# A change to a kernel

A Trainium2 kernel in raw Bass for eight cores. Each change is traced through the code before it is run; then its result is given, and at the end why.

## The inputs

From the reference program:

~~~python
D_MODEL = 1024
BATCH = 8
SEQ = 2048
DEPTH = 2
DEC_BATCH = 128
DEC_SEQ = 4
PAST_LEN = 16384
D_PLE = 256
EPS = 1e-6
A_GROUPS = 4
D_A = D_MODEL // 2
A_CH = D_A // A_GROUPS
CHUNK = 128
D_B = D_MODEL // 2
CONV_W = 3
C_GROUPS = 4
D_C = D_MODEL // 2
C_CH = D_C // C_GROUPS
POOL_WINDOWS = (2, 4, 8, 16)
MAX_WIN = 16
N_BRANCH = 3
SPLITS = (D_A, 2 * D_A, 2 * D_A + D_B, 2 * D_A + 2 * D_B, 2 * D_A + 3 * D_B, 2 * D_A + 3 * D_B + D_C)
D_IN_TOTAL = 2 * D_A + 3 * D_B + D_C + N_BRANCH * D_MODEL
D_FF = 2816
def setup_inputs(seed: int = 0) -> dict:
    key = jax.random.key(seed)
    ks = iter(jax.random.split(key, 48))
    def nrm(shape, scale):
        return jax.random.normal(next(ks), shape, jnp.float32) * scale
    def gain(shape):
        return 1.0 + nrm(shape, 0.05)
    L = DEPTH
    return {
        'x_prompt': nrm((BATCH, SEQ, D_MODEL), 1.0),
        'x_sample': nrm((DEC_BATCH, DEC_SEQ, D_MODEL), 1.0),
        'state_conv': nrm((L, DEC_BATCH, CONV_W - 1, D_B), 1.0),
        'state_pool': nrm((L, DEC_BATCH, MAX_WIN - 1, D_C), 1.0),
        'p_prompt': nrm((L, BATCH, SEQ, D_PLE), 1.0),
        'p_sample': nrm((L, DEC_BATCH, DEC_SEQ, D_PLE), 1.0),
        'g_ffn1': gain((L, D_MODEL)),
        'w_ffn1_up': nrm((L, D_MODEL, 2 * D_FF), D_MODEL ** -0.5),
        'w_ffn1_down': nrm((L, D_FF, D_MODEL), D_FF ** -0.5),
        'g_mix': gain((L, D_MODEL)),
        'w_in': nrm((L, D_MODEL, D_IN_TOTAL), D_MODEL ** -0.5),
        'a_ln_g': gain((L, D_A)),
        'a_ln_b': nrm((L, D_A), 0.02),
        'a_ws': nrm((L, A_GROUPS, CHUNK, CHUNK), 0.5 * CHUNK ** -0.5),
        'a_bs': 1.0 + nrm((L, A_GROUPS, CHUNK), 0.1),
        'a_out': nrm((L, D_A, D_MODEL), D_A ** -0.5),
        'b_conv': nrm((L, CONV_W, D_B), CONV_W ** -0.5),
        'b_out': nrm((L, D_B, D_MODEL), D_B ** -0.5),
        'c_w': nrm((L, C_GROUPS, C_CH, C_CH), C_CH ** -0.5),
        'c_scale': 1.0 + nrm((L, D_C), 0.1),
        'c_out': nrm((L, D_C, D_MODEL), D_C ** -0.5),
        'w_o': nrm((L, D_MODEL, D_MODEL), D_MODEL ** -0.5),
        'g_ffn2': gain((L, D_MODEL)),
        'w_ffn2_up': nrm((L, D_MODEL, 2 * D_FF), D_MODEL ** -0.5),
        'w_ffn2_down': nrm((L, D_FF, D_MODEL), D_FF ** -0.5),
        'g_ple': gain((L, D_MODEL)),
        'w_ple_gate': nrm((L, D_MODEL, D_MODEL), D_MODEL ** -0.5),
        'w_ple_proj': nrm((L, D_PLE, D_MODEL), D_PLE ** -0.5),
        'g_final': gain((D_MODEL,)),
    }
~~~

## The kernel

This version passes the check below. Parts that the changes do not touch are left out, as marked.

~~~python
import numpy as np
from contextlib import ExitStack
import concourse.bass as bass
import concourse.mybir as mybir
from concourse.bass_utils import run_bass_kernel_spmd
F32 = mybir.dt.float32
BF16 = mybir.dt.bfloat16
AF = mybir.ActivationFunctionType
ALU = mybir.AluOpType
L = 2
D = 1024
DFF = 2816
NF = DFF // 128
DIN = 6144
EPS = 1e-6
NUNIT = 20
UNIT = 1024
NTA = 3
NV = 56
TT = 1088
HEAD = 4
TAIL = 3
LAGS = {"down": (0, 1), "wo": (0, 2), "ple": (1, 2)}
APPLIES = {"down": 8, "wo": 2, "ple": 2, "up": 4, "u": 8, "xc": 8}
G_FFN1, G_MIX, G_FFN2, G_PLE, C_SCALE, B_CONV, LN_G, LN_B = 0, 8, 16, 24, 32, 36, 48, 52
MERGED = [4, 5, 6, 7, 16, 17, 18, 19]
BRANCHES = (1, 2, 0)
BRANCH_ROW = (0, 8, 12)
RSTDX_ENDS = [(4, 8), (3, 6, 9)]
GROUPS = [[(0, 512), (512, 512)], [(0, 384), (384, 384), (768, 320)]]
PARTS = [[[("p", 0, 512)]] * 2, [[("p", 0, 384)]] * 2 + [[("p", 0, 256), ("s", 256, 64)]]]
BLOCKS = [[[0, 1, 2, 3], [4, 5, 6, 7]], [[0, 1, 2], [3, 4, 5], [6, 7, 8]]]
NBLK = [8, 9]
def group_of(t, i):
    return next(g for g, b in enumerate(BLOCKS[t]) if i in b)
def block(i):
    return i * 128, (64 if i == 8 else 128)
class Tally:
    def __init__(self):
        self.sems, self.value, self.after, self.make = {}, {}, {}, None
    def restart(self):
        self.value = {}
    def sem(self, name):
        if name not in self.sems:
            self.sems[name] = self.make(name)
        return self.sems[name]
    def tick(self, name, *key, by=1):
        self.value[name] = self.value.get(name, 0) + by
        self.after[name, key] = self.value[name]
        return self.sem(name), by
    def land(self, name, *key):
        return self.tick(name, *key, by=16)
    def done(self, name, *key):
        return self.sem(name), self.after.get((name, key), 1)
class Ring:
    def __init__(self):
        self.turn, self.held, self.at = 0, {}, {}
    def take(self, among, key, freed_by):
        i = among[self.turn % len(among)]
        self.turn += 1
        self.at[key] = (i, self.held.get(i))
        self.held[i] = freed_by
class CountingWalk:
    def matmul(self, *a, **k):
        return self
# ... lines 66 to 68 left out
    def __init__(self, e):
        self.e, self.seen = e, {}
    def wait_ge(self, sem, n):
        if self.seen.get(sem.num, 0) < n:
            self.seen[sem.num] = n
            self.e.wait_ge(sem, n)
def build_nc():
    nc = bass.Bass("TRN2", target_bir_lowering=False)
    def din(name, shape):
        return nc.dram_tensor(name, list(shape), F32, kind="ExternalInput").ap()
    def dout(name, shape):
        return nc.dram_tensor(name, list(shape), F32, kind="ExternalOutput").ap()
# ... lines 81 to 98 left out
    T = Tally()
    tick, land, done = T.tick, T.land, T.done
    banks_ring, ringA, ringB, ringX, ringR = Ring(), Ring(), Ring(), Ring(), Ring()
# ... lines 102 to 104 left out
        def ffn(w):
            for f in range(NF):
                slabs["up", t, l, w, f] = [(w_up[w][l, :, o + f * 128:o + (f + 1) * 128], 8, 128) for o in (0, DFF)]
            for d in range(8):
                slabs["down", t, l, w, d] = [(w_dn[w][l, a * 128:b * 128, d * 128:(d + 1) * 128], b - a, 128)
                                             for a, b in ((0, 8), (8, 16), (16, NF))]
        def by_chunk(name, src, o, n):
            for j in range(n):
                slabs[name, t, l, j] = [(src[l, :, o + j * 128:o + (j + 1) * 128], 8, 128)]
# ... lines 114 to 141 left out
    def send():
        while len(sent) < len(parts):
            n = len(sent)
            if n >= NUNIT and parts[n - NUNIT][0] not in last_use:
                return
            sent.append(parts[n])
            steps.append(("load", parts[n], last_use[parts[n - NUNIT][0]] if n >= NUNIT else None))
    def free_slab(key, event):
        last_use[key] = event
        send()
    def schedule():
        squares, sums, applies, jobs = [], [], [], []
        age = [0]
        def add(*step):
            steps.append(step)
        def item(*step):
            steps.append(step)
            age[0] += 1
            while squares and squares[0][0] <= age[0]:
                add("sq", *squares.pop(0)[1])
            while sums and sums[0][0] <= age[0]:
                stat()
            for _ in range(min(len(applies), APPLIES.get(step[0], 0))):
                add("apply", *applies.pop(0))
            if jobs:
                for job in jobs.pop(0):
                    run_job(*job)
        def stat():
            t, n, d, g = sums.pop(0)[1]
            while any(entry[1] == (t, n, d, g) for entry in squares):
                add("sq", *squares.pop(0)[1])
            add("stat", t, n, d, g)
            if d == 7 and n == 8:
                add("rstdf", t, g)
            elif d == 7:
                scale(t, n, g)
        def scale(t, n, g):
            ringR.take(range(2), (t, n, g), ("apply", t, n, g, 7))
            add("rstd", t, n, g)
            for c in range(8):
                applies.append((t, n, g, c))
        def need(t, n, g):
            while any(entry[1][:2] == (t, n) and entry[1][3] == g for entry in sums):
                stat()
            while (t, n, g, 7) in applies:
                add("apply", *applies.pop(0))
        def after_x(kind, t, n, d, g):
            sq_lag, sum_lag = LAGS[kind]
            sums.append((age[0] + sum_lag, (t, n, d, g)))
            if sq_lag:
                squares.append((age[0] + sq_lag, (t, n, d, g)))
            else:
                add("sq", t, n, d, g)
        def bank(key, freed_by):
            banks_ring.take(free_banks, key, freed_by)
        def run_job(what, *k):
            if what == "xsq":
                ringX.take(range(3), ("xsq",) + k, ("xsq",) + k)
                add("xsq", *k)
            elif what == "h":
                ringX.take(range(3), ("hb",) + k, ("htr",) + k)
                bank(("htr",) + k, ("hev",) + k)
                add("h", *k)
            elif what == "x":
                bank(("xtr",) + k + (0,), ("xcpa",) + k)
                bank(("xtr",) + k + (1,), ("xcpd",) + k)
                add("x", *k)
            elif what == "y":
                t, i = k
                si = stage_turn[0] % 2
                stage_turn[0] += 1
                bank(("ytr", t, i, 0), ("ycp", t, i, 0))
                bank(("ytr", t, i, 1), ("ycp", t, i, 1))
                add("ystore", t, i, si, stage_hold[si])
                stage_hold[si] = (f"yout{si}", t, i)
            elif what == "biases":
                add("setup_mask")
                bank(("wsum", 0), ("biasmat", 0))
                bank(("wsum", 1), ("biasmat", 1))
                bank(("bdsum",), ("biassmat",))
                add("biases")
            else:
                add(what, *k)
        free_banks[:] = range(6)
        add("setup")
        for i in range(4):
            add("xload", 0, i)
        add("gain_rows", 0)
        send()
        for i in range(4, 8):
            add("xload", 0, i)
        add("setup_loads")
        for i in range(4):
            run_job("xsq", 0, i)
        run_job("rstdx", 0, 0, 4)
        for i in range(4):
            run_job("h", 0, i)
        jobs += [[("xsq", 0, 4), ("xsq", 0, 5)], [("xsq", 0, 6), ("xsq", 0, 7), ("rstdx", 0, 4, 8)],
                 [("h", 0, 4), ("h", 0, 5)], [("h", 0, 6), ("h", 0, 7)], [("x", 0, 0)], [("x", 0, 1)], [("biases",)]]
        jobs += [[("x", 0, i)] for i in range(2, 8)]
        for t in range(2):
            G = GROUPS[t]
            ng = len(G)
            grp = range(ng)
            def ffn(l, w, t=t, ng=ng, grp=grp):
                n = 4 * l + 2 * w
                def up(f, g):
                    k = (t, l, w, f, g)
                    bank(("up_g",) + k, ("silu",) + k)
                    bank(("up_u",) + k, ("act",) + k)
                    ringA.take(range(NTA), ("silu",) + k, ("act",) + k)
                    need(t, n, g)
                    item("up", *k)
# ... lines 255 to 272 left out
                p_left = list(range(NBLK[t])) if w == 0 else []
                def down(d, g):
                    k = (t, l, w, d, g)
                    bank(("down",) + k, ("res",) + k)
                    item("down", *k)
                    after_x("down", t, n + 1, d, g)
                    if p_left:
                        i = p_left.pop(0)
                        bank(("ptr", t, l, i), ("pcopy", t, l, i))
                        add("pload", t, l, i)
# ... lines 283 to 291 left out
            def mixer(l, t=t, ng=ng, grp=grp):
                pcs_due = []
                def pc():
                    k = pcs_due.pop(0)
                    bank(("pc",) + k, ("pcs",) + k)
                    add("pc", *k)
# ... lines 298 to 324 left out
                def sgate():
                    k = sg_due.pop(0)
                    bank(("sg",) + k, ("sgb",) + k)
                    ringB.take(range(2), ("sgb",) + k, ("sgmul",) + k)
                    add("sgate", *k)
# ... lines 330 to 373 left out
                for g in grp:
                    for d in range(8):
# ... lines 376 to 378 left out
                        if g == ng - 1:
                            free_slab(("wo", t, l, d), ("wo", t, l, d, g))
            def ple(l, t=t, ng=ng, grp=grp):
                for g in grp:
                    need(t, 4 * l + 3, g)
# ... lines 384 to 395 left out
            for l in range(L):
                ffn(l, 0)
                mixer(l)
                ffn(l, 1)
                if l == L - 1:
                    assert not jobs
                    if t == 0:
                        add("gain_rows", 1)
                        for i in range(9):
                            add("xload", 1, i)
                        jobs += [[], [], [], [], [], [], [("xsq", 1, 0)], [("xsq", 1, 1)],
                                 [("xsq", 1, 2)], [("rstdx", 1, 0, 3)], [("h", 1, 0)], [("h", 1, 1)], [("h", 1, 2)],
                                 [("xsq", 1, 3)], [("xsq", 1, 4)], [("xsq", 1, 5)],
                                 [("rstdx", 1, 3, 6)], [("h", 1, 3), ("h", 1, 4)], [("h", 1, 5), ("xsq", 1, 6)], [("xsq", 1, 7)],
                                 [("xsq", 1, 8)], [("rstdx", 1, 6, 9)], [("h", 1, 6), ("h", 1, 7)], [("h", 1, 8)],
                                 [("y", 0, 0)], [("y", 0, 1)], [("x", 1, 0)], [("y", 0, 2)]]
                        for i in range(1, 6):
                            jobs += [[("x", 1, i)], [("y", 0, i + 2)]]
                        jobs += [[("x", 1, i)] for i in range(6, 9)]
                    else:
                        jobs += [[]] * 10 + [[("y", 1, i)] for i in range(3)] + [[]] * 5 + [[("y", 1, i)] for i in range(3, 6)]
                ple(l)
            if t == 0:
                bank_at["stat_bank"] = (5, banks_ring.held[5])
                free_banks[:] = range(5)
# ... lines 421 to 426 left out
    with ExitStack() as es:
        def sb(name, shape, dt=F32):
            return es.enter_context(nc.sbuf_tensor("sb_" + name, list(shape), dt))
        xT = sb("xT", [128, 8, TT])
        hT = sb("hT", [128, 8, TT], BF16)
        R = sb("R", [128, 22, TT], BF16)
        pT = sb("pT", [128, 2, TT], BF16)
        units = [sb(f"unit{i}", [128, UNIT], BF16) for i in range(NUNIT)]
        stage = [sb(f"stage{i}", [128, D]) for i in range(2)]
# ... lines 436 to 450 left out
        scr = sb("scr", [128, 1]); epsb = sb("epsb", [128, 1])
# ... lines 452 to 457 left out
        gfin = sb("gfin", [128, D])
# ... lines 459 to 461 left out
        banks = [es.enter_context(nc.psum_tensor(f"bank{i}", [128, 512], F32)) for i in range(8)]
        T.make = lambda name: es.enter_context(nc.semaphore("s_" + name))
# ... lines 464 to 468 left out
        gain_rows = levs[:, :, :].rearrange("p a t -> p (a t)")[:, 0:D]
        lng, lnb = stage[0][0:64, 0:512], stage[0][0:64, 512:1024]
        banks_bf = [b[:, :].bitcast(BF16) for b in banks]
        def slab_views(key):
            return [units[unit_of[key, q]][:, 0:kc * c].rearrange("p (k c) -> p k c", c=c) for q, (_, kc, c) in enumerate(slabs[key])]
        def part_in(key, q):
            return done(f"unit{unit_of[key, q]}", key, q)
        def v_block(i):
            return R[:64, 20, 0:512] if i == 8 else v_rows[:, i * 512:(i + 1) * 512]
        def vcol(l, off, c):
            o = l * NV + off + c
            return vec_sb[:, o:o + 1]
        def gain_col(n, c):
            return vcol(n // 4, (G_FFN1, G_MIX, G_FFN2, G_PLE)[n % 4], c)
        def cols(t, g):
            c0, n = GROUPS[t][g]
            return c0, n, slice(c0, c0 + n)
        def stat_bank(g):
            return banks[7 - g]
        def x_rows(i):
            return R[:, 4 + 2 * i:6 + 2 * i, :].rearrange("p a t -> p (a t)").bitcast(F32)[:block(i)[1], 0:D]
        def square(t, g, d):
            c0, n = GROUPS[t][g]
            if t:
                return R[:, d, c0:c0 + n]
            if g == 0:
                return R[:, d // 2, (d % 2) * 512:(d % 2) * 512 + 512]
            rows = (cinp[:, :] if d < 4 else xcs[:, :, :].rearrange("p a t -> p (a t)")).bitcast(BF16)
            return rows[:, (d % 4) * 512:(d % 4) * 512 + 512]
        def h_rows(key):
            return xcb[xcb_at[key][0]][:, :].bitcast(BF16)[:block(key[2])[1], 0:D]
        def xsrc(t, i):
            return (xs, 64) if i == 8 else (xp[t * 1024 + i * 128:t * 1024 + (i + 1) * 128, :], 128)
        def tensor_program(e):
            w = Waits(e)
            def take(*key):
                b, freed = bank_at[key]
                if freed:
                    w.wait_ge(*done(*freed))
                return banks[b]
            def chain(out, pairs, each=None):
                last = None
                for i, (lt, rh) in enumerate(pairs):
                    if each:
                        w.wait_ge(*done(*each(i)))
                    last = e.matmul(out, lt, rh, start=(i == 0), stop=(i == len(pairs) - 1))
                return last
            def weights(*key):
                for q in range(len(slabs[key])):
                    w.wait_ge(*part_in(key, q))
                return slab_views(key)
            def from_h(t, nn, g, b, wt, cs, m):
                pairs = [(wt[:, kk, 0:m], hT[:, kk, cs]) for kk in range(8)]
                if nn == 0:
                    w.wait_ge(*done("hev", t, BLOCKS[t][g][-1]))
                    return chain(b, pairs)
                return chain(b, pairs, lambda kk: ("apply", t, nn, g, kk))
            for st in steps:
                kind, k = st[0], st[1:]
                if kind == "h":
                    t, i = k
                    _, m = block(i)
                    w.wait_ge(*done("ident"))
                    w.wait_ge(*done("hb", *k))
                    b = banks_bf[bank_at[("htr",) + k][0]]
                    take("htr", *k)
                    src = h_rows(("hb",) + k)
                    for c in range(8):
                        last = e.transpose(b[:, c * 128:c * 128 + m], src[:, c * 128:(c + 1) * 128], ident_bf[:m, :m])
                    last.then_inc(*tick("htr", *k))
                elif kind == "x":
                    t, i = k
# ... lines 541 to 555 left out
                elif kind == "stat":
# ... lines 557 to 559 left out
                    if nn == 8:
                        if d == 7:
                            for i in BLOCKS[t][g]:
                                t0, m = block(i)
                                o = t0 - c0
                                last = chain(stat_bank(g)[:m, i:i + 1], [(square(t, g, c)[:, o:o + m], ones_bf[:, 0:1]) for c in range(8)])
                            last.then_inc(*tick("stat8", t, g))
                        continue
                    if (t, nn, d, g) == (1, 1, 0, 2):
# ... lines 569 to 668 left out
                elif kind == "wo":
# ... lines 670 to 673 left out
                    chain(b[:, :n], [(wt[:, kk, :], R[:, MERGED[kk], cs]) for kk in range(8)],
                          lambda kk: ("mg", t, l, kk, g, BRANCHES[2])).then_inc(*tick("wo", *k))
                elif kind == "ple":
                    t, l, d, g = k
# ... lines 678 to 686 left out
                elif kind == "ystore":
# ... lines 688 to 690 left out
                    for hh in range(2):
                        b = take("ytr", t, i, hh)
                        for c in range(4):
                            last = e.transpose(b[:m, c * 128:(c + 1) * 128], xT[:, 4 * hh + c, t0:t0 + m], ident[:, :])
                        last.then_inc(*tick("ytr", t, i, hh))
        def scalar_program(e):
            w = Waits(e)
            def tmpA_for(*key):
                i, freed = tmpA_at[key]
                if freed:
                    w.wait_ge(*done(*freed))
                return tmpA[i]
            def bank_of(*key):
                w.wait_ge(*done(*key))
                return banks[bank_at[key][0]]
            for st in steps:
                kind, k = st[0], st[1:]
                if kind == "xsq":
# ... lines 709 to 711 left out
                    if freed:
                        w.wait_ge(*done(*freed))
                    w.wait_ge(*done(f"xin{i}", t, i))
                    w.wait_ge(*done("consts"))
                    e.activation(out=h_rows(("xsq",) + k), in_=x_rows(i), func=AF.Square, accum_out=xsum[:m, t, i:i + 1]).then_inc(*tick("xsq", *k))
                elif kind == "rstdx":
                    t, lo, hi = k
                    w.wait_ge(*done("xsq", t, hi - 1))
                    e.activation(out=rstdx[:, t, lo:hi], in_=xsum[:, t, lo:hi], func=AF.Ln, bias=epsb[:, 0:1], scale=1.0 / 1024.0).then_inc(*tick("lnx", t, hi))
                    w.wait_ge(*done("lnx", t, hi))
                    e.activation(out=rstdx[:, t, lo:hi], in_=rstdx[:, t, lo:hi], func=AF.Exp, scale=-0.5).then_inc(*tick("rstdx", t, hi))
                elif kind == "h":
                    t, i = k
                    t0, m = block(i)
                    if t == 1 and i < 8:
                        w.wait_ge(*done("pg", 0, L - 1, 7, i // 4))
                    w.wait_ge(*done("htr", *k))
                    src = banks_bf[bank_at[("htr",) + k][0]].rearrange("p (c t) -> p c t", t=128)[:, :, :m]
                    e.activation(out=hT[:, :, t0:t0 + m], in_=src, func=AF.Copy).then_inc(*tick("hev", *k))
                elif kind == "x":
                    t, i = k
                    t0, m = block(i)
                    src = bank_of("xtr", t, i, 0)[:, :].rearrange("p (c t) -> p c t", t=128)[:, :, :m]
                    if t == 1 and i < 8:
                        w.wait_ge(*done("ytr", 0, i, 1))
                    e.activation(out=xT[:, 0:4, t0:t0 + m], in_=src, func=AF.Copy).then_inc(*tick("xcpa", t, i))
                elif kind == "rstdf":
                    t, g = k
                    w.wait_ge(*done("stat8", t, g))
                    blks = BLOCKS[t][g]
                    for lo, hi, m in ((blks[0], min(blks[-1] + 1, 8), 128), (8, blks[-1] + 1, 64)):
                        if lo < hi:
                            e.activation(out=rstdf[:m, t, lo:hi], in_=stat_bank(g)[:m, lo:hi], func=AF.Ln, bias=epsb[:m, 0:1]).then_inc(*tick("lnf", t, hi))
                            w.wait_ge(*done("lnf", t, hi))
                            last = e.activation(out=rstdf[:m, t, lo:hi], in_=rstdf[:m, t, lo:hi], func=AF.Exp, scale=-0.5)
                    last.then_inc(*tick("rstdf", *k))
                elif kind == "sq":
                    t, nn, d, g = k
# ... lines 750 to 758 left out
                    else:
                        dst = (R if nn % 4 == 0 else hT)[:, d, cs]
                    e.activation(out=dst, in_=xT[:, d, cs], func=AF.Square).then_inc(*tick("sq", *k))
                elif kind == "rstd":
                    t, nn, g = k
# ... lines 764 to 767 left out
                    if freed:
                        w.wait_ge(*done(*freed))
                    w.wait_ge(*done("stat", t, nn, g))
                    e.activation(out=rstd[i][:, :n], in_=stat_bank(g)[:, :n], func=AF.Ln, bias=epsb[:, 0:1], scale=1.0).then_inc(*tick("ln", *k))
                    w.wait_ge(*done("ln", *k))
                    e.activation(out=rstd[i][:, :n], in_=rstd[i][:, :n], func=AF.Exp, scale=-0.5).then_inc(*tick("rstd", *k))
                elif kind == "up":
                    n = cols(k[0], k[4])[1]
                    src = bank_of("up_g", *k)
                    e.activation(out=tmpA_for("silu", *k)[:, :n], in_=src[:, :n], func=AF.Silu).then_inc(*tick("silu", *k))
                elif kind == "pload":
                    t, l, i = k
                    t0, m = block(i)
                    src = bank_of("ptr", *k)[:, 0:256].rearrange("p (k c) -> p k c", c=128)[:, :, :m]
                    e.activation(out=pT[:, :, t0:t0 + m], in_=src, func=AF.Copy).then_inc(*tick("pcopy", *k))
                elif kind == "state":
                    l = k[0]
                    for q, (m, dst) in enumerate(((32, cins[:, :, 0:32]), (120, xcs[:, :, 0:120]), (120, xcs[:, :, 120:240]))):
                        src = bank_of("sttr", l, q)[:, :].rearrange("p (j c) -> p j c", c=128)[:, :, :m]
                        e.activation(out=dst, in_=src, func=AF.Copy).then_inc(*tick("stcopy", l, q))
                elif kind == "u":
                    t, l, j, g = k
                    c0, n, cs = cols(t, g)
                    src = bank_of("u", *k)
                    e.activation(out=R[:, j, cs], in_=src[:, :n], func=AF.Gelu_apprx_tanh).then_inc(*tick("ugelu", *k))
                elif kind == "v":
                    t, l, i = k
# ... lines 795 to 797 left out
                    if i == 8 and l:
                        w.wait_ge(*done("va_out", l - 1))
                    e.activation(out=dst, in_=src[:m, :], func=AF.Gelu_apprx_tanh, accum_out=vstat[:m, i, 0:1]).then_inc(*tick("vgelu", *k))
                    w.wait_ge(*done("vgelu", *k))
                    e.activation(out=tmpA_for("vsq", *k)[:m, :], in_=dst, func=AF.Square, accum_out=vstat[:m, i, 1:2]).then_inc(*tick("vsq", *k))
                elif kind == "vstats":
                    w.wait_ge(*done("vvar", *k))
                    e.activation(out=vstat[:, :, 7], in_=vstat[:, :, 4], func=AF.Ln).then_inc(*tick("vln", *k))
                    w.wait_ge(*done("vln", *k))
                    e.activation(out=vstat[:, :, 5], in_=vstat[:, :, 7], func=AF.Exp, scale=-0.5).then_inc(*tick("vexp", *k))
                elif kind == "vn":
                    t, l, i = k
                    _, m = block(i)
                    w.wait_ge(*done("vnmr", t, l))
                    src = vg_s[:, :] if i == 8 else v_block(i)
                    e.activation(out=v_block(i), in_=src, func=AF.Identity, scale=vstat[:m, i, 5:6], bias=vstat[:m, i, 6:7]).then_inc(*tick("vn", *k))
                    if i == 8:
                        w.wait_ge(*done("vn", *k))
# ... lines 816 to 820 left out
                elif kind == "xc":
# ... lines 822 to 824 left out
                    if freed:
                        w.wait_ge(*done(*freed))
                    for what, o, n in PARTS[t][g]:
                        dst = xcb[i][:, 15:15 + n] if what == "p" else xcs[:, j, 240:304]
                        last = e.activation(out=dst, in_=src[:, o:o + n], func=AF.Copy)
                    last.then_inc(*tick("xccopy", *k))
                elif kind == "pc":
# ... lines 832 to 834 left out
                    w.wait_ge(*done("vec"))
                    e.activation(out=R[:, 12 + j, cs], in_=src[:, :n], func=AF.Copy, scale=vcol(l, C_SCALE, j)).then_inc(*tick("pcs", *k))
                elif kind in ("trc", "trp"):
                    l, freed = k
                    w.wait_ge(*done(kind, l))
                    w.wait_ge(*done(*freed))
                    m0, m1 = (2, 32) if kind == "trc" else (15, 64)
                    e.activation(out=stage[1][0:m0, 0:512], in_=banks[bank_at[kind, l, 0][0]][0:m0, :], func=AF.Copy)
                    e.activation(out=stage[1][0:m1, 512:1024], in_=banks[bank_at[kind, l, 1][0]][0:m1, :], func=AF.Copy).then_inc(*tick(kind + "_copy", l))
                elif kind == "merge":
                    n = cols(k[0], k[3])[1]
                    src = bank_of("gate", *k)
                    e.activation(out=tmpA_for("gsig", *k)[:, :n], in_=src[:, :n], func=AF.Sigmoid).then_inc(*tick("gsig", *k))
                elif kind == "ple":
                    n = cols(k[0], k[3])[1]
                    src = bank_of("pg", *k)
                    e.activation(out=tmpA_for("psig", *k)[:, :n], in_=src[:, :n], func=AF.Sigmoid).then_inc(*tick("psig", *k))
        def vector_program(e):
            w = Waits(e)
            taps_before = pool_before = None
            def tmpB_for(*key):
                i, freed = tmpB_at[key]
                if freed:
                    w.wait_ge(*done(*freed))
                return tmpB[i]
            def bank_of(*key):
                w.wait_ge(*done(*key))
                return banks[bank_at[key][0]]
            for st in steps:
# ... lines 864 to 886 left out
                                                          op0=ALU.mult, op1=ALU.add)
                        last.then_inc(*tick("biasmat", l))
                    b = bank_of("bdsum")
                    for l in range(L):
                        for j in range(4):
                            js, bs = slice(j * 64, (j + 1) * 64), slice((4 * l + j) * 64, (4 * l + j + 1) * 64)
                            last = e.scalar_tensor_tensor(out=biass[:, l, js], in0=b[:, bs], scalar=lnb_k[:, l, j:j + 1], in1=biass[:, l, js],
                                                          op0=ALU.mult, op1=ALU.add)
                    last.then_inc(*tick("biassmat"))
                elif kind == "h":
                    t, i = k
                    m = block(i)[1]
                    freed = xcb_at[("hb",) + k][1]
                    if freed:
                        w.wait_ge(*done(*freed))
                    w.wait_ge(*done("g1in", t))
                    w.wait_ge(*done("rstdx", t, next(hi for hi in RSTDX_ENDS[t] if i < hi)))
                    e.scalar_tensor_tensor(out=h_rows(("hb",) + k), in0=x_rows(i), scalar=rstdx[:m, t, i:i + 1], in1=gain_rows[:m, :],
                                           op0=ALU.mult, op1=ALU.mult).then_inc(*tick("hb", *k))
                elif kind == "x":
                    t, i = k
                    t0, m = block(i)
                    src = bank_of("xtr", t, i, 1)[:, :].rearrange("p (c t) -> p c t", t=128)[:, :, :m]
                    if t == 1 and i < 8:
                        w.wait_ge(*done("ytr", 0, i, 1))
                    e.tensor_copy(out=xT[:, 4:8, t0:t0 + m], in_=src).then_inc(*tick("xcpd", t, i))
                elif kind == "apply":
# ... lines 914 to 919 left out
                                           op0=ALU.mult, op1=ALU.mult).then_inc(*tick("apply", *k))
                elif kind == "up":
                    t, l, wh, f, g = k
                    c0, n, cs = cols(t, g)
                    w.wait_ge(*done("silu", *k))
                    if l == 0 and wh == 0:
                        if f >= 4 and (f - 4) // 2 < NBLK[t]:
                            w.wait_ge(*done("xtr", t, (f - 4) // 2, 1))
                        elif t == 1 and f < 4:
                            w.wait_ge(*done("stat8", 0, 1))
                    b = bank_of("up_u", *k)
                    e.tensor_tensor(out=R[:, f, cs], in0=tmpA[tmpA_at[("silu",) + k][0]][:, :n], in1=b[:, :n], op=ALU.mult).then_inc(*tick("act", *k))
                elif kind == "down":
                    t, l, wh, d, g = k
                    c0, n, cs = cols(t, g)
                    b = bank_of("down", *k)
                    if l == 0 and wh == 0:
                        w.wait_ge(*done("xcpa", t, BLOCKS[t][g][-1]))
                        w.wait_ge(*done("xcpd", t, BLOCKS[t][g][-1]))
                    e.scalar_tensor_tensor(out=xT[:, d, cs], in0=b[:, :n], scalar=0.5, in1=xT[:, d, cs],
                                           op0=ALU.mult, op1=ALU.add).then_inc(*tick("res", *k))
                elif kind == "vstats":
                    t, l = k
                    w.wait_ge(*done("consts"))
                    w.wait_ge(*done("vsq", t, l, NBLK[t] - 1))
                    e.tensor_scalar(out=vstat[:, :, 2], in0=vstat[:, :, 0], scalar1=1.0 / 512.0, scalar2=None, op0=ALU.mult).then_inc(*tick("vmean", *k))
                    e.tensor_tensor(out=vstat[:, :, 3], in0=vstat[:, :, 0], in1=vstat[:, :, 0], op=ALU.mult).then_inc(*tick("vsum2", *k))
                    w.wait_ge(*done("vsum2", *k))
# ... lines 948 to 1001 left out
                elif kind == "xc":
# ... lines 1003 to 1016 left out
                    for what, po, m in PARTS[t][g]:
# ... lines 1018 to 1026 left out
                        for q in range(1, j + 2):
                            kk, lo = (2 ** (q - 1)) * sh, (2 ** q - 1) * sh
                            dst = lev[(q - 1) % 2][:, 0:tot]
                            if q > 1:
                                w.wait_ge(*done("lev", k, what, q - 1))
                            e.tensor_tensor(out=dst[:, lo:tot], in0=cur[:, lo:tot], in1=cur[:, lo - kk:tot - kk], op=ALU.add).then_inc(*tick("lev", k, what, q))
                            cur = dst
                        w.wait_ge(*done("lev", k, what, j + 1))
                        out = R[:, 16 + j, c0 + po:c0 + po + m]
                        if t == 0 and g == 0:
# ... lines 1037 to 1067 left out
                elif kind == "merge":
# ... lines 1069 to 1076 left out
                    else:
# ... lines 1078 to 1081 left out
                        dst = acc[:, :n] if br == BRANCHES[1] else R[:, MERGED[d], cs]
                        e.tensor_tensor(out=dst, in0=acc[:, :n], in1=ta[:, :n], op=ALU.add).then_inc(*tick("mg", *k))
                elif kind == "wo":
                    t, l, d, g = k
# ... lines 1086 to 1091 left out
                    tb = tmpB_for("pmul", *k)
                    w.wait_ge(*done("psig", *k))
                    b = bank_of("pp", *k)
                    e.tensor_tensor(out=tb[:, :n], in0=tmpA[tmpA_at[("psig",) + k][0]][:, :n], in1=b[:, :n], op=ALU.mult).then_inc(*tick("pmul", *k))
                    w.wait_ge(*done("pmul", *k))
                    e.tensor_tensor(out=xT[:, d, cs], in0=xT[:, d, cs], in1=tb[:, :n], op=ALU.add).then_inc(*tick("padd", *k))
                elif kind == "ystore":
                    t, i, si, freed = k
                    _, m = block(i)
                    w.wait_ge(*done(*freed))
                    w.wait_ge(*done("gfin"))
                    w.wait_ge(*done("rstdf", t, group_of(t, i)))
                    for hh in range(2):
                        b = bank_of("ytr", t, i, hh)
                        hs = slice(hh * 512, hh * 512 + 512)
                        e.scalar_tensor_tensor(out=stage[si][:m, hs], in0=b[:m, :], scalar=rstdf[:m, t, i:i + 1], in1=gfin[:m, hs],
                                               op0=ALU.mult, op1=ALU.mult).then_inc(*tick("ycp", t, i, hh))
        def gpsimd_program(e):
            w = Waits(e)
            for st in steps:
                kind, k = st[0], st[1:]
                if kind == "setup":
                    e.memset(ones_f, 1.0).then_inc(*tick("ones"))
                    w.wait_ge(*done("ones"))
                    e.affine_select(out=ident[:], in_=ones_f, pattern=[[1, 128]], compare_op=ALU.is_equal, fill=0.0, base=0,
                                    channel_multiplier=-1)
                    e.affine_select(out=ident_bf[:], in_=ones_f, pattern=[[1, 128]], compare_op=ALU.is_equal, fill=0.0, base=0,
                                    channel_multiplier=-1).then_inc(*tick("ident"))
                    e.affine_select(out=mask, in_=ones_f, pattern=[[1, 128]], compare_op=ALU.is_ge, fill=0.0, base=0,
                                    channel_multiplier=-1).then_inc(*tick("mask"))
                    e.memset(ones_bf[:], 1.0 / 1024.0)
                    e.memset(epsb[:], EPS)
                    for j in range(4):
                        win = 2 ** (j + 1)
                        e.memset(invcnt[:, j, win - 1:16], 1.0 / win)
                        for q in range(win - 1):
                            e.memset(invcnt[:, j, q:q + 1], 1.0 / (q + 1))
                    e.memset(vstat[:], 1.0)
                    e.memset(xsum[:], 1.0)
                    e.memset(hist_p[:], 0.0)
                    e.memset(hist_c[:], 0.0).then_inc(*tick("consts"))
                    e.dma_start(out=cw_b[:], in_=c_w.rearrange("l g c d -> c l g d")).then_inc(*land("cw"))
                elif kind == "load":
                    (key, q), event = k
                    if event:
                        w.wait_ge(*done(*event))
                    src = slabs[key][q][0]
                    e.dma_start(out=slab_views(key)[q], in_=src.rearrange("(k p) c -> p k c", p=128)).then_inc(*land(f"unit{unit_of[key, q]}", key, q))
                elif kind == "vn" and k[2] == 8:
                    l = k[1]
                    w.wait_ge(*done("lnin", l))
                    w.wait_ge(*done("vhat", l))
                    e.tensor_tensor(out=vg_s[:, :], in0=vg_s[:, :], in1=lng, op=ALU.mult).then_inc(*tick("vgain", l))
                    w.wait_ge(*done("vgain", l))
                    e.tensor_tensor(out=vg_s[:, :], in0=vg_s[:, :], in1=lnb, op=ALU.add).then_inc(*tick("va", l))
        def sync_program(e):
            w = Waits(e)
            for st in steps:
                kind, k = st[0], st[1:]
                if kind == "gain_rows":
                    t = k[0]
                    if t:
                        w.wait_ge(*done("pfin", 0, L - 1, 3, 1))
                    e.dma_start(out=gain_rows, in_=g1_d.partition_broadcast(128)).then_inc(*land("g1in", t))
                elif kind == "setup_loads":
                    e.dma_start(out=vec_sb[:], in_=vecs).then_inc(*land("vec"))
                    e.dma_start(out=wsT_f, in_=wsT_d.rearrange("l g s t -> s (l g) t")).then_inc(*land("wsin"))
                    e.dma_start(out=bd_f, in_=bd_d.rearrange("l g s t -> s (l g) t")).then_inc(*land("bdin"))
                    for l in range(L):
                        e.dma_start(out=bias4[:, l, :], in_=bias4_d[l].partition_broadcast(128)).then_inc(*land("biasin"))
                        e.dma_start(out=biass[:, l, :], in_=biass_d[l].partition_broadcast(128)).then_inc(*land("biasin"))
                    e.dma_start(out=gfin[:], in_=gfin_d.partition_broadcast(128)).then_inc(*land("gfin"))
                elif kind == "xload":
                    t, i = k
                    src, m = xsrc(t, i)
                    if t:
                        w.wait_ge(*done("down", 0, L - 1, 1, 7, len(GROUPS[0]) - 1))
                    e.dma_start(out=x_rows(i), in_=src).then_inc(*land(f"xin{i}", t, i))
                elif kind == "pload":
                    t, l, i = k
                    if i >= 2:
                        w.wait_ge(*done("ptr", t, l, i - 2))
                    elif l or t:
                        pt, pl = (t, 0) if l else (t - 1, 1)
                        w.wait_ge(*done("ptr", pt, pl, NBLK[pt] - 1))
                    src = ps_[l, :, :] if i == 8 else pp[l, t * 1024 + i * 128:t * 1024 + (i + 1) * 128, :]
                    e.dma_start(out=pstage[i % 2][:block(i)[1], :], in_=src).then_inc(*land(f"pin{i % 2}", t, l, i))
                elif kind == "state_in":
                    l, freed0, freed1 = k
                    w.wait_ge(*done(*freed0))
                    w.wait_ge(*done(*freed1))
                    e.dma_start(out=stage[0][0:32, 0:512], in_=sconv[l]).then_inc(*land("state", l, 0))
                    e.dma_start(out=stage[0][0:120, 512:1024], in_=spool[l, 0:120, :]).then_inc(*land("state", l, 1))
                    e.dma_start(out=stage[1][0:120, 0:512], in_=spool[l, 120:240, :]).then_inc(*land("state", l, 2))
                    e.dma_start(out=pool_s[l, 0:176, :], in_=spool[l, 64:240, :]).then_inc(*land("keep_out", l))
                elif kind == "lnin":
                    l = k[0]
                    w.wait_ge(*done("sttr", l, 1))
                    e.dma_start(out=lng, in_=lng_d[l].partition_broadcast(64)).then_inc(*land("lnin", l, 0))
                    e.dma_start(out=lnb, in_=lnb_d[l].partition_broadcast(64)).then_inc(*land("lnin", l))
                elif kind == "vn" and k[2] == 8:
                    l = k[1]
                    w.wait_ge(*done("va", l))
                    e.dma_start(out=va_s[l], in_=vg_s[:, :]).then_inc(*land("va_out", l))
                elif kind in ("trc", "trp"):
                    l = k[0]
                    w.wait_ge(*done(kind + "_copy", l))
                    d0, d1, m0, m1 = (conv_p[l], conv_s[l], 2, 32) if kind == "trc" else (pool_p[l], pool_s[l, 176:240, :], 15, 64)
                    e.dma_start(out=d0, in_=stage[1][0:m0, 0:512]).then_inc(*land(kind + "_out", l, 0))
                    e.dma_start(out=d1, in_=stage[1][0:m1, 512:1024]).then_inc(*land(kind + "_out", l))
                elif kind == "ystore":
                    t, i, si, _ = k
                    _, m = block(i)
                    w.wait_ge(*done("ycp", t, i, 1))
                    dst = ys if i == 8 else yp[t * 1024 + i * 128:t * 1024 + (i + 1) * 128, :]
                    e.dma_start(out=dst, in_=stage[si][:m, :]).then_inc(*land(f"yout{si}", t, i))
            for name in ("keep_out", "va_out", "trc_out", "trp_out", "yout0", "yout1"):
                w.wait_ge(T.sem(name), T.value[name])
        programs = (tensor_program, scalar_program, vector_program, gpsimd_program, sync_program)
        for program in programs:
            program(CountingWalk())
        T.restart()
        with nc.Block() as blk:
            blk.tensor(tensor_program)
            blk.scalar(scalar_program)
            blk.vector(vector_program)
# ... lines 1218 to 1268 left out
_NC_CACHE = {}
# ... lines 1270 to 1287 left out
~~~

## The check

Each version is built for the chip and then run in the instruction-level simulator with its race detector on. The run must end, and the outputs must be finite and agree with the reference within bounds. A version can fail by a data race, a semaphore race, a deadlock, NaN or inf, wrong values, a read of memory that it has not written, or a refusal by the build. The simulator fills memory that was never written with NaN and refuses most reads of bytes that still belong to an earlier tile.

## Change 1, to the kernel above

~~~diff
--- before.py
+++ after.py
@@ -20,7 +20,7 @@
 TT = 1088
 HEAD = 4
 TAIL = 3
-LAGS = {"down": (0, 1), "wo": (0, 2), "ple": (1, 2)}
+LAGS = {"down": (0, 1), "wo": (0, 2), "ple": (1, 3)}
 APPLIES = {"down": 8, "wo": 2, "ple": 2, "up": 4, "u": 8, "xc": 8}
 G_FFN1, G_MIX, G_FFN2, G_PLE, C_SCALE, B_CONV, LN_G, LN_B = 0, 8, 16, 24, 32, 36, 48, 52
 MERGED = [4, 5, 6, 7, 16, 17, 18, 19]
@@ -198,8 +198,10 @@
             if what == "xsq":
                 ringX.take(range(3), ("xsq",) + k, ("xsq",) + k)
                 add("xsq", *k)
+            elif what == "hb":
+                ringX.take(range(3), ("hb",) + k, ("htr",) + k)
+                add("hb", *k)
             elif what == "h":
-                ringX.take(range(3), ("hb",) + k, ("htr",) + k)
                 bank(("htr",) + k, ("hev",) + k)
                 add("h", *k)
             elif what == "x":
@@ -208,14 +210,16 @@
                 add("x", *k)
             elif what == "y":
                 t, i = k
+                bank(("ytr", t, i, 0), ("ycp", t, i, 0))
+                bank(("ytr", t, i, 1), ("ycp", t, i, 1))
+                if t == 1 and i >= 2:
+                    add("ystore", t, i, i, None)
+                    return
                 si = stage_turn[0] % 2
                 stage_turn[0] += 1
-                bank(("ytr", t, i, 0), ("ycp", t, i, 0))
-                bank(("ytr", t, i, 1), ("ycp", t, i, 1))
                 add("ystore", t, i, si, stage_hold[si])
                 stage_hold[si] = (f"yout{si}", t, i)
             elif what == "biases":
-                add("setup_mask")
                 bank(("wsum", 0), ("biasmat", 0))
                 bank(("wsum", 1), ("biasmat", 1))
                 bank(("bdsum",), ("biassmat",))
@@ -224,21 +228,25 @@
                 add(what, *k)
         free_banks[:] = range(6)
         add("setup")
-        for i in range(4):
+        add("xload", 0, 0)
+        add("gain_rows", 0)
+        for i in range(1, 4):
             add("xload", 0, i)
-        add("gain_rows", 0)
         send()
         for i in range(4, 8):
             add("xload", 0, i)
-        add("setup_loads")
         for i in range(4):
             run_job("xsq", 0, i)
         run_job("rstdx", 0, 0, 4)
         for i in range(4):
+            run_job("hb", 0, i)
+        for i in range(4):
             run_job("h", 0, i)
-        jobs += [[("xsq", 0, 4), ("xsq", 0, 5)], [("xsq", 0, 6), ("xsq", 0, 7), ("rstdx", 0, 4, 8)],
-                 [("h", 0, 4), ("h", 0, 5)], [("h", 0, 6), ("h", 0, 7)], [("x", 0, 0)], [("x", 0, 1)], [("biases",)]]
-        jobs += [[("x", 0, i)] for i in range(2, 8)]
+        jobs += [[("xsq", 0, 4), ("xsq", 0, 5)], [("xsq", 0, 6), ("xsq", 0, 7), ("rstdx", 0, 4, 8), ("hb", 0, 4), ("hb", 0, 5)],
+                 [("h", 0, 4), ("hb", 0, 6), ("h", 0, 5), ("hb", 0, 7)], [("h", 0, 6), ("h", 0, 7)]]
+        jobs += [[("x", 0, i)] for i in range(8)]
+        jobs[5].append(("setup_loads",))
+        jobs += [[], [], [], [], [("setup_mask",)], [], [], [("biases",)]]
         for t in range(2):
             G = GROUPS[t]
             ng = len(G)
@@ -403,12 +411,13 @@
                         add("gain_rows", 1)
                         for i in range(9):
                             add("xload", 1, i)
-                        jobs += [[], [], [], [], [], [], [("xsq", 1, 0)], [("xsq", 1, 1)],
-                                 [("xsq", 1, 2)], [("rstdx", 1, 0, 3)], [("h", 1, 0)], [("h", 1, 1)], [("h", 1, 2)],
-                                 [("xsq", 1, 3)], [("xsq", 1, 4)], [("xsq", 1, 5)],
-                                 [("rstdx", 1, 3, 6)], [("h", 1, 3), ("h", 1, 4)], [("h", 1, 5), ("xsq", 1, 6)], [("xsq", 1, 7)],
-                                 [("xsq", 1, 8)], [("rstdx", 1, 6, 9)], [("h", 1, 6), ("h", 1, 7)], [("h", 1, 8)],
-                                 [("y", 0, 0)], [("y", 0, 1)], [("x", 1, 0)], [("y", 0, 2)]]
+                        jobs += [[], [], [], [], [("xsq", 1, 0)], [("xsq", 1, 1)], [("xsq", 1, 2)], [("rstdx", 1, 0, 3)],
+                                 [("hb", 1, 0)], [("hb", 1, 1)], [("h", 1, 0), ("hb", 1, 2)], [("h", 1, 1)],
+                                 [("h", 1, 2), ("xsq", 1, 3)], [("xsq", 1, 4)], [("xsq", 1, 5)], [("rstdx", 1, 3, 6)],
+                                 [("hb", 1, 3), ("hb", 1, 4), ("xsq", 1, 6)], [("h", 1, 3), ("h", 1, 4), ("hb", 1, 5), ("xsq", 1, 7)],
+                                 [("h", 1, 5), ("xsq", 1, 8)], [("rstdx", 1, 6, 9)],
+                                 [("hb", 1, 6), ("hb", 1, 7)], [("h", 1, 6), ("h", 1, 7), ("hb", 1, 8)], [("h", 1, 8)], [("y", 0, 0)],
+                                 [("y", 0, 1)], [("x", 1, 0)], [("y", 0, 2)]]
                         for i in range(1, 6):
                             jobs += [[("x", 1, i)], [("y", 0, i + 2)]]
                         jobs += [[("x", 1, i)] for i in range(6, 9)]
@@ -495,6 +504,8 @@
                 return R[:, d // 2, (d % 2) * 512:(d % 2) * 512 + 512]
             rows = (cinp[:, :] if d < 4 else xcs[:, :, :].rearrange("p a t -> p (a t)")).bitcast(BF16)
             return rows[:, (d % 4) * 512:(d % 4) * 512 + 512]
+        def y_rows(t, i, si):
+            return x_rows(i) if si >= 2 else stage[si][:block(i)[1], :]
         def h_rows(key):
             return xcb[xcb_at[key][0]][:, :].bitcast(BF16)[:block(key[2])[1], 0:D]
         def xsrc(t, i):
@@ -737,6 +748,7 @@
                     e.activation(out=xT[:, 0:4, t0:t0 + m], in_=src, func=AF.Copy).then_inc(*tick("xcpa", t, i))
                 elif kind == "rstdf":
                     t, g = k
+                    e.activation(out=scr[:, 0:1], in_=epsb[:, 0:1], func=AF.Ln)
                     w.wait_ge(*done("stat8", t, g))
                     blks = BLOCKS[t][g]
                     for lo, hi, m in ((blks[0], min(blks[-1] + 1, 8), 128), (8, blks[-1] + 1, 64)):
@@ -893,7 +905,7 @@
                             last = e.scalar_tensor_tensor(out=biass[:, l, js], in0=b[:, bs], scalar=lnb_k[:, l, j:j + 1], in1=biass[:, l, js],
                                                           op0=ALU.mult, op1=ALU.add)
                     last.then_inc(*tick("biassmat"))
-                elif kind == "h":
+                elif kind == "hb":
                     t, i = k
                     m = block(i)[1]
                     freed = xcb_at[("hb",) + k][1]
@@ -926,7 +938,7 @@
                         if f >= 4 and (f - 4) // 2 < NBLK[t]:
                             w.wait_ge(*done("xtr", t, (f - 4) // 2, 1))
                         elif t == 1 and f < 4:
-                            w.wait_ge(*done("stat8", 0, 1))
+                            w.wait_ge(*done("stat8", 0, 0))
                     b = bank_of("up_u", *k)
                     e.tensor_tensor(out=R[:, f, cs], in0=tmpA[tmpA_at[("silu",) + k][0]][:, :n], in1=b[:, :n], op=ALU.mult).then_inc(*tick("act", *k))
                 elif kind == "down":
@@ -1098,13 +1110,14 @@
                 elif kind == "ystore":
                     t, i, si, freed = k
                     _, m = block(i)
-                    w.wait_ge(*done(*freed))
+                    if freed:
+                        w.wait_ge(*done(*freed))
                     w.wait_ge(*done("gfin"))
                     w.wait_ge(*done("rstdf", t, group_of(t, i)))
                     for hh in range(2):
                         b = bank_of("ytr", t, i, hh)
                         hs = slice(hh * 512, hh * 512 + 512)
-                        e.scalar_tensor_tensor(out=stage[si][:m, hs], in0=b[:m, :], scalar=rstdf[:m, t, i:i + 1], in1=gfin[:m, hs],
+                        e.scalar_tensor_tensor(out=y_rows(t, i, si)[:, hs], in0=b[:m, :], scalar=rstdf[:m, t, i:i + 1], in1=gfin[:m, hs],
                                                op0=ALU.mult, op1=ALU.mult).then_inc(*tick("ycp", t, i, hh))
         def gpsimd_program(e):
             w = Waits(e)
@@ -1130,6 +1143,7 @@
                     e.memset(xsum[:], 1.0)
                     e.memset(hist_p[:], 0.0)
                     e.memset(hist_c[:], 0.0).then_inc(*tick("consts"))
+                elif kind == "setup_loads":
                     e.dma_start(out=cw_b[:], in_=c_w.rearrange("l g c d -> c l g d")).then_inc(*land("cw"))
                 elif kind == "load":
                     (key, q), event = k
@@ -1154,6 +1168,7 @@
                         w.wait_ge(*done("pfin", 0, L - 1, 3, 1))
                     e.dma_start(out=gain_rows, in_=g1_d.partition_broadcast(128)).then_inc(*land("g1in", t))
                 elif kind == "setup_loads":
+                    w.wait_ge(*done("up_u", 0, 0, 0, HEAD - 1, 0))
                     e.dma_start(out=vec_sb[:], in_=vecs).then_inc(*land("vec"))
                     e.dma_start(out=wsT_f, in_=wsT_d.rearrange("l g s t -> s (l g) t")).then_inc(*land("wsin"))
                     e.dma_start(out=bd_f, in_=bd_d.rearrange("l g s t -> s (l g) t")).then_inc(*land("bdin"))
@@ -1166,6 +1181,9 @@
                     src, m = xsrc(t, i)
                     if t:
                         w.wait_ge(*done("down", 0, L - 1, 1, 7, len(GROUPS[0]) - 1))
+                    elif i >= 4:
+                        for q in range(2):
+                            w.wait_ge(*part_in(("up", 0, 0, 0, 0), q))
                     e.dma_start(out=x_rows(i), in_=src).then_inc(*land(f"xin{i}", t, i))
                 elif kind == "pload":
                     t, l, i = k
@@ -1204,8 +1222,8 @@
                     _, m = block(i)
                     w.wait_ge(*done("ycp", t, i, 1))
                     dst = ys if i == 8 else yp[t * 1024 + i * 128:t * 1024 + (i + 1) * 128, :]
-                    e.dma_start(out=dst, in_=stage[si][:m, :]).then_inc(*land(f"yout{si}", t, i))
-            for name in ("keep_out", "va_out", "trc_out", "trp_out", "yout0", "yout1"):
+                    e.dma_start(out=dst, in_=y_rows(t, i, si)).then_inc(*land(f"yout{si}", t, i))
+            for name in ("keep_out", "va_out", "trc_out", "trp_out") + tuple(f"yout{i}" for i in range(9)):
                 w.wait_ge(T.sem(name), T.value[name])
         programs = (tensor_program, scalar_program, vector_program, gpsimd_program, sync_program)
         for program in programs:
~~~

### Trace

1. The hunks, in order.
- `LAGS["ple"]` goes from `(1, 2)` to `(1, 3)`; this moves `stat`, `rstd` and `rstdf` steps.
- `run_job` gains a `hb` job with the ringX slot (xcb); `h` keeps only its bank.
- A `y` job with t=1, i>=2 passes si=i and no hold. `setup_mask` leaves `biases`.
- In the prologue, `gain_rows` moves behind `xload 0`, `setup_loads` moves to `jobs[5]`, and the job lists are rewritten.
- The t=1 preload jobs are rewritten.
- `y_rows` sends si>=2 to `x_rows(i)`, which is R.
- `rstdf` gains a dummy Ln into `scr`.
- The vector `h` step becomes `hb`. The act wait changes from `stat8 (0,1)` to `stat8 (0,0)`.
- Vector and sync `ystore` use `y_rows`.
- The `cw` DMA moves to `setup_loads`. Sync waits on `up_u` there, and xloads 4 to 7 wait on the first up slab.
- The final waits cover yout0 to yout8.

2. Sum lag. `after_x` stores `age[0] + sum_lag`, and `item` runs due squares, then sums, then applies, then jobs. Taking ple as `down` is printed (item, then `after_x`), t=0 ple has items 1 to 16. The d=7 sum of g0 (item 8) is due at item 11 and that of g1 (item 16) at item 19. Item 19 falls among the t=1 ups. For n=4, `need(t, n, g)` before each up flushes the sums and applies, so the delay cannot put an up ahead of its `rstd`.

3. The `y` jobs for t=1 have an exact margin. Does `y(1,0)` precede the `rstdf` on which vector waits? `[[]] * 10` puts it at item 11. The g0 sum falls due at 8+3 = 11, and `while sums and sums[0][0] <= age[0]` runs before `jobs.pop(0)`, so `stat` and `rstdf` come first. For g1, item 16 gives 19; jobs 10+3+5 put `y(1,3)` at item 19. The order is again right, with no slack. The ple body is partly left out.

4. The act wait. With stat8(0,1) at item 19 and t=1 ups from item 17, the old wait would name a later step; the new one names item 11. Is R still protected? `square` for t=0, g=0 uses `R[:, d // 2, ...]`, rows 0 to 3, exactly the f<4 rows. For g=1 it returns cinp or xcs, which act never writes. So stat8(0,0) covers the readers of R. The rows from 4 up still wait on `xtr`. Later mixer writers of cinp and xcs follow tensor results issued after stat8(0,1), and the Trainium skill states that MATMULs complete in program order.

5. ringX in the prologue, three slots. xsq0 to xsq3 take 0,1,2,0. hb0 takes 1 (freed by xsq1), hb1 takes 2, hb2 takes 0 (xsq3), hb3 takes 1 (freed by htr0). All four hb steps precede the h steps; can vector stall for ever at hb3? Tensor has nothing to do in a `hb` step, so `h 0` runs after `w.wait_ge(*done("hb", *k))` for hb0 and ticks htr0. It cannot stall.

Next xsq4 takes 2 (htr1), xsq5 takes 0 (htr2), xsq6 takes 1 (htr3), xsq7 takes 2 (xsq4), hb4 takes 0 (xsq5), hb5 takes 1 (xsq6). At item 3, h4 precedes hb6 (slot 2, xsq7), and hb7 takes 0, freed by htr4. Each release stands earlier in the steps.

6. ringX for t=1, slots a, b, c. xsq0 to xsq2 take a,b,c, then hb0, hb1, hb2 take a,b,c. xsq3 to xsq5 wait on htr0, htr1, htr2, with h2 ahead of xsq3 at item 13. hb3, hb4, xsq6 take a,b,c; then h3 and h4 precede hb5 (a, htr3) and xsq7 (b, htr4). xsq8 takes c (xsq6). hb6 takes a (htr5, item 19), hb7 takes b (xsq7), hb8 takes c (xsq8), h8 is item 23. No release is later than its waiter.

7. hT reuse and up order. The scalar `h` for t=1 waits on `pg(0, 1, 7, i // 4)`. Blocks 0 to 2 (items 11 to 13) need item 8, blocks 4 and 5 (items 18, 19) need item 16. An up of t=1 waits on hev of blocks 2, 5, 8, placed at items 13, 19, 23, each no later than before (13, 19, 24). The middle of the up order is left out, but no deadline moved later. For t=0, h7 remains at item 4.

8. x jobs. x(0,i) is item 5+i. If g0 and g1 of f=4 follow the eight HEAD items, f=4+2i begins at item 9+4i, behind x(0,i). For t=1, x(1,0) is item 26 after y(0,0) at 24; x(1,5) is 36 after y(0,5) at 33; x(1,7) is 39 after y(0,7) at 37. The `ytr` waits point backwards.

9. Output rows in R. `x_rows(2)` is R rows 8 and 9; `x_rows(8)` is rows 20 and 21. Do squares still live there? For t=1 they are `R[:, d, ...]` with d up to 7, so i>=2 is disjoint, and i=0, 1, which would hit rows 4 to 7, stay in `stage`. The earlier readers are the last `down` matmuls; vector waits on `rstdf`, scalar on `stat8`, which tensor completes after them. Rows of two blocks do not overlap. Each view is fp32 [m, 1024] and starts 4-byte aligned, a legal vector output; nothing rewrites these rows of R behind the store.

10. Semaphores for the stores. si=2 to 8 gives yout2 to yout8, one landing of 16 each. stage_turn is 8 after t=0, so y(1,0) and y(1,1) take 0 and 1 with their holds. Sync waits on `ycp(t, i, 1)`; vector issues the halves in order on one semaphore. The drain reads `T.value["yout8"]`; the i=6 to 8 jobs must lie in left-out lines, as earlier outputs needed them.

11. Setup loads. `jobs[5]` is item 6; the wait names `up_u(0,0,0,3,0)`, a HEAD up printed earlier in the schedule. `gfin`, `cw` and the biases are needed from the end of the first ffn on. Could the aliases `wsT_f`, `bd_f`, `mask` be overwritten between items 7 and 17? Their definitions are left out; the printed writes there are units, tmpA, R and xT, and no printed line places them in those. This stays open but without evidence of a fault.

12. xload 4 to 7 wait on the unit semaphores of `("up", 0, 0, 0, 0)`, sent before that step; those loads have no event. A reload of the units follows the g1 up, which needs h7 and so xin7, so sync's wait is ordered before the next increment.

13. The dummy Ln reads `epsb`, set before `consts`, for which scalar waited at `xsq`. `scr` is [128, 1]; its writes printed here come from scalar alone, whose queue is strict FIFO by the Trainium skill, so scalar's own wait on `ln` or `lnf` behind each dummy Ln covers it before the next one. It closes.

14. Weighing. The riskiest new access is vector's write into R rows 8 to 21, closed by `rstdf` and the t=1 square rows 0 to 7; the narrowest margin is item 11, closed by sums running before jobs. The relaxed act wait matches the square placement. Only the hidden setup aliases remain uncertain. The forecast is a pass.

Verdict before the run: it passes the check (chance of passing: 86 in 100).

### Result

The version passed the check. It also gave the right result on a Trainium2 chip.

## Why change 1 passed

A near version deadlocked:

~~~text
DeadlockException: Deadlock detected!
simulate(): machine quiescent with 5 timeline(s) still parked — deadlock:
  Core 0: DVE waits for PE, PE waits for DVE.
  Core 0: DVE is stuck at I-27937 (EventSemaphore, just before kernel.py:943): s_stat8 (Sem184) is 1 and must be >= 2. PE I-8910 (Matmult, kernel.py:525) would add 1, but comes 71 instructions after I-8839, where PE is stuck; 3 more instructions would add to it.
  Core 0: PE is stuck at I-8839 (EventSemaphore, just before kernel.py:548): s_hb (Sem101) is 11 and must be >= 12. DVE I-27942 (TensorScalarPtr, kernel.py:916) would add 1, but comes 5 instructions after I-27937, where DVE is stuck; 5 more instructions would add to it.
[cut]
~~~

From that version to this one:

~~~diff
--- before.py
+++ after.py
@@ -939,5 +939,5 @@
                             w.wait_ge(*done("xtr", t, (f - 4) // 2, 1))
                         elif t == 1 and f < 4:
-                            w.wait_ge(*done("stat8", 0, 1))
+                            w.wait_ge(*done("stat8", 0, 0))
                     b = bank_of("up_u", *k)
                     e.tensor_tensor(out=R[:, f, cs], in0=tmpA[tmpA_at[("silu",) + k][0]][:, :n], in1=b[:, :n], op=ALU.mult).then_inc(*tick("act", *k))
~~~

The tightest place is vector's act write in the first t=1 ups (`R[:, f, cs]`, f < 4), which overwrites rows that earlier squares occupied. With `LAGS["ple"]` at `(1, 3)`, counting ple as items 1 to 16, stat8(0,0) falls at item 11 and stat8(0,1) at item 19. The ups start at item 17. `w.wait_ge(*done("stat8", 0, 0))` names a step already behind.

It also suffices: `square` puts t=0, g=0 in R rows 0 to 3 and g=1 in cinp or xcs, so only g=0 readers must finish.

The near version keeps `done("stat8", 0, 1)`. Its message: s_stat8 is 1 and must be 2, with DVE parked just before the act. Eight hb of t=0 plus four make the awaited 12th hb(1,3), queued on DVE behind the item-17 up. PE stops at h(1,3) in item 18, short of item 19's stat8. Each waits for the other.

The passing kernel held the same wait safely: lag 2 put the stat at item 18, where `item` runs sums before jobs, and DVE's hb work sat in that later `h` step. The rule comes from the code: each engine walks `steps` in order. The message confirms it.

The trace in hindsight. The forecast was right. Step 4 decided it: old wait at item 19, ups from 17, and R rows 0 to 3 covered by stat8(0,0). It did not follow the old wait to the PE and DVE cycle through hb(1,3).

Step 11 is false in "the biases are needed from the end of the first ffn on": the vector code of the `biases` job reads `in1=biass[:, l, js]`, and that job is item 20 of 44 ups, as the step's own count says.

Step 11's setup aliases, step 10's y jobs for i=6 to 8, the up order of steps 7, 8 and 11 (step 11 calls it printed, but the loops that call `up` are not) and step 2's ple body rested on left-out lines. The pass leaves no fault there in the simulator, and the chip result was right.

To carry over. When a lag is lengthened or a job is split across engines, place each wait and the step that satisfies it by item number, and check that no engine must pass the waiter's later work to reach it. A wait may be narrowed only while every reader of the overwritten rows stays covered.
